# A change to a kernel

A Trainium2 kernel in raw Bass. Each change is traced through the code before it is run; then its result is given, and at the end why.

## The inputs

From the reference program:

~~~python
D_MODEL = 1024
BATCH = 1
SEQ = 128
DEPTH = 2
DEC_BATCH = 1
DEC_SEQ = 256
PAST_LEN = 128
GRID_W = 64
Q_BLOCK = 128
ROPE_BASE = 10000.0
NORM_EPS = 1e-6
DIFF_HEADS = 4
DIFF_QK_DIM = 32
DIFF_V_DIM = 2 * DIFF_QK_DIM
MLA_HEADS = 4
MLA_Q_RANK = 256
MLA_KV_RANK = 128
MLA_NOPE_DIM = 64
MLA_ROPE_DIM = 32
MLA_V_DIM = 64
GQA_HEADS = 8
GQA_KV_HEADS = 2
GQA_HEAD_DIM = 64
GQA_GROUP = GQA_HEADS // GQA_KV_HEADS
MIX_WIDTH = DIFF_HEADS * DIFF_V_DIM + MLA_HEADS * MLA_V_DIM + GQA_HEADS * GQA_HEAD_DIM
IN_SIZES = (DIFF_HEADS * 2 * DIFF_QK_DIM, DIFF_HEADS * 2 * DIFF_QK_DIM, DIFF_HEADS * DIFF_V_DIM,
            MLA_Q_RANK, MLA_KV_RANK, MLA_ROPE_DIM,
            GQA_HEADS * GQA_HEAD_DIM, GQA_KV_HEADS * GQA_HEAD_DIM, GQA_KV_HEADS * GQA_HEAD_DIM)
PEER_HEADS = 8
PEER_N_KEYS = 128
PEER_N_EXPERTS = PEER_N_KEYS * PEER_N_KEYS
PEER_KEY_DIM = 256
PEER_TOPK = 16
PEER_BLOCK = 128
kernel_name = "hybrid_diffusion_peer_trunk_step"
~~~

The reference program's inputs, by name, type and shape:

~~~text
x_prompt: float32 [1, 128, 1024]
x_sample: float32 [1, 256, 1024]
c: float32 [1, 1024]
cache_diff_k: float32 [1, 2, 128, 4, 2, 32]
cache_diff_v: float32 [1, 2, 128, 4, 64]
cache_mla_ckv: float32 [1, 2, 128, 128]
cache_mla_krope: float32 [1, 2, 128, 32]
cache_gqa_k: float32 [1, 2, 128, 2, 64]
cache_gqa_v: float32 [1, 2, 128, 2, 64]
c_ctx: float32 [1024]
w_mod: float32 [2, 1024, 6144]
b_mod: float32 [2, 6144]
w_in: float32 [2, 1024, 1952]
diff_lambda: float32 [2, 4, 32]
diff_subln_g: float32 [2, 64]
mla_q_norm_g: float32 [2, 256]
mla_kv_norm_g: float32 [2, 128]
mla_w_uq: float32 [2, 256, 384]
mla_w_ukv: float32 [2, 128, 512]
gqa_q_norm_g: float32 [2, 64]
gqa_k_norm_g: float32 [2, 64]
w_out: float32 [2, 1024, 1024]
ln1_g: float32 [2, 1024]
ln1_b: float32 [2, 1024]
ln2_g: float32 [2, 1024]
ln2_b: float32 [2, 1024]
peer_wq: float32 [2, 1024, 2048]
peer_keys: float32 [2, 8, 2, 128, 128]
peer_u: float32 [2, 16384, 1024]
peer_v: float32 [2, 16384, 1024]
~~~

## The kernel

This version passes the check below. Parts that the changes do not touch are left out, as marked.

~~~python
import itertools
import math
from contextlib import ExitStack
import concourse.bass as bass
from concourse import mybir
F32 = mybir.dt.float32
I32 = mybir.dt.int32
U32 = mybir.dt.uint32
ALU = mybir.AluOpType
ACT = mybir.ActivationFunctionType
X = mybir.AxisListType.X
P = 128
D = 1024
KT = D // P
L = 2
PAST = 128
GRID_W = 64
EPS = 1e-6
ALPHA = (2 * L) ** 0.25
N_EXP = 128 * 128
TOPK = 16
R_HEADS = 8
SLOTS = R_HEADS * TOPK
AQ, AK, AV, CQ, CKV, KR, GQ, GK, GV, WIN = 0, 256, 512, 768, 1024, 1152, 1184, 1696, 1824, 1952
CA_K, CA_V, CA_CKV, CA_KR, CA_GK, CA_GV, CA_N = 0, 256, 512, 640, 672, 800, 928
G_Q, G_K, G_SUB, G_KV, G_CQ, G_N = 0, 64, 128, 192, 320, 576
WT = 2048 + 256
IN_T = 8
IN_C = WIN // IN_T
OUT_T = 4
WQ_T = 8
MOD_T = 4
UQ_N = 384
UKV_N = 512
MATS = 20
SCALE = [32 ** -0.5] * 8 + [96 ** -0.5] * 4 + [64 ** -0.5] * 8
RING = 15
WRING = 3
HALF = SLOTS // 2
PART = SLOTS // 4
TOKS = P // PART
STRIP = PART * PART // TOKS
GELU_C = (2 / math.pi) ** 0.5
RROWS = 2
BLOCKS = {"P": (0,), "S": (1, 2)}
KEYS = {"P": 1, "S": 3}
KV = 3840
AREA = KV + 4224
def lambda_init(l):
    return 0.8 - 0.6 * math.exp(-0.3 * l)
COST = {"mod": 2.8, "madd": 1.3, "cols": 1.5, "ln1": 5.5, "h_t": 2.5, "win": 6.8, "prep": (1.2, 7, 2.6, 3), "k_t": 2, "q_t": 4, "q_rope": 1.5,
        "qm_t": 1, "cache_t": 2, "kv_mla": 5, "heads": 2, "mix": 1, "wout": 3.6, "ln_x": (2.5, 5.2, 2.5),
        "ln_h": 5.2, "route": 1.5, "topk": 4.7, "pick": (4.4, 6.5, 4.4, 6.5), "fin": (1.3, 6.5, 2.5), "idx_t": 1}
def cost_of(x):
    c = COST[x[0]]
    return c[x[4]] if type(c) is tuple else c
PREP_PIECES = {"P": 2, "S": 4}
HEAD_TURNS = 3
WIN_ORDER = (3, 4, 5, 6, 7, 0, 1, 2)
def ln1_steps(l, s, b):
    return [("ln1", l, s, b, 0), ("h_t", l, s, b, 0)]
def win_steps(l, s):
    out = []
    for n in WIN_ORDER:
        out.append(("win", l, s, n, 0))
        if n == 4:
            out += [("prep", l, s, b, 0) for b in BLOCKS[s]]
        if n == 7:
            out += [("prep", l, s, b, i) for b in BLOCKS[s] for i in range(1, max(PREP_PIECES[s] - 1, 2))]
    if s == "S":
        out += [("prep", l, s, b, 3) for b in BLOCKS[s]]
    return out
def key_steps(l, s):
    out = [("k_t", l, s, b, 0) for b in BLOCKS[s]]
    if s == "S":
        out += [("cache_t", l, s, 0, 0)]
    return out + [("kv_mla", l, s, 0, 0)]
def block_steps(l, s, b):
    out = [("q_t", l, s, b, 0), ("q_rope", l, s, b, 0), ("qm_t", l, s, b, 0)]
    out += [("heads", l, s, b, i) for i in range(MATS + HEAD_TURNS)]
    out += [("mix", l, s, b, 0), ("h_t", l, s, b, 1)]
    out += [("wout", l, s, b, n) for n in range(OUT_T)]
    out += [("ln_x", l, s, b, i) for i in range(3)] + [("ln_h", l, s, b, 0), ("h_t", l, s, b, 2)]
    for n in range(WQ_T + 1):
        out += [("route", l, s, b, n)]
        if n >= 2:
            out += [("topk", l, s, b, n - 2)]
        if n - 2 == R_HEADS // 2 - 1:
            out += [("pick", l, s, b, i) for i in (0, 1)]
        if n == WQ_T - 1:
            out += [("idx_t", l, s, b, 0)]
    return out + [("topk", l, s, b, R_HEADS - 1)] + [("pick", l, s, b, i) for i in (2, 3)] + [("idx_t", l, s, b, 1)]
def mod_steps(l, rows_=range(6)):
    return [("mod", l, "", row, c) for row in rows_ for c in range(MOD_T)]
def fill(steps, fillers, after):
    out, todo, due = [], list(fillers), 0
    for x in steps:
        out.append(x)
        due += after.get(x[0], 0)
        out += todo[:int(due)]
        todo, due = todo[int(due):], due % 1
    return out + todo
BEHIND = 4
LEAD = PART + 2 * BEHIND
BLEND = "u" * LEAD + ("vvvv" + "uuuu") * ((SLOTS - LEAD) // 4) + "v" * (SLOTS - (SLOTS - LEAD))
H_BACK = 96
PACE = {"u": 0.5, "v": 1.0}
def weave(l, b, side, beside=()):
# ... lines 109 to 113 left out
    def gathers_to(n):
        while sum(count.values()) < n:
            at = sum(count.values())
            kind = BLEND[at]
            k = count[kind]
            run = len(BLEND[at:n]) - len(BLEND[at:n].lstrip(kind))
            if kind == "v":
                run = -(-run // 4) * 4
            run = min(run, k // PART * PART + PART - k)
            if kind == "u" and acts_due:
                run = min(run, acts_due[0] - k)
            out.append((kind, l, "", b, (k, run)))
            count[kind] += run
            if acts_due and (count["u"] == acts_due[0] or kind == "v" and count["u"] == SLOTS):
                out.append(("act", l, "", b, acts_due.pop() // PART - 1))
            if kind == "u" and count[kind] % PART == 0:
                out.append(("gelu", l, "", b, count[kind] // PART - 1))
                acts_due.append(count[kind] + BEHIND)
    gathers_to(4)
    for x in side:
        out.append(x)
        done += 0 if x in beside else cost_of(x)
        gathers_to(4 + sum(w <= ahead[-1] * done / cost + 1e-6 for w in ahead[1:]))
    gathers_to(2 * SLOTS)
    return out
def fins(l, b):
    return [("fin", l, "", b, i) for i in range(3)]
def early_mod(x):
    return x[0] == "mod" and (x[1] == 0 or x[3] < 4)
def plan():
    p, s1, s2 = ln1_steps(0, "P", 0), ln1_steps(0, "S", 1), ln1_steps(0, "S", 2)
    win = win_steps(0, "P")
    first = mod_steps(0, (1, 0))
    steps = [("cond", 0, "", 0, 0)] + first[:2] + p[:1] + first[2:] + [("madd", 0, "", 0, 0), ("cols", 0, "", 0, 0)] + p[1:]
    steps += win[:1] + s1[:1] + win[1:5] + s1[1:] + s2[:1] + win[5:9] + s2[1:] + win[9:]
    prompt = key_steps(0, "P") + block_steps(0, "P", 0)
    mix, norm = prompt.index(("mix", 0, "P", 0, 0)), prompt.index(("ln_h", 0, "P", 0, 0))
    cut = prompt.index(("pick", 0, "P", 0, 1)) + 1
    project = prompt.index(("wout", 0, "P", 0, OUT_T - 1)) + 1
    rest = mod_steps(0, (5,)) + mod_steps(1, range(4))
    steps += fill(prompt[:mix], mod_steps(0, (2,)) + [("madd", 0, "", 0, 1)] + mod_steps(0, (3, 4)) + rest[:2],
                  {"k_t": 1, "kv_mla": 1, "q_t": 1, "qm_t": 2, "heads": 0.45})
    steps += prompt[mix:project] + [("madd", 0, "", 0, 2), ("cols", 0, "", 0, 1)] + fill(prompt[project:norm], rest[2:7], {"ln_x": 2})
    steps += fill(prompt[norm:cut], rest[7:] + [("madd", 0, "", 0, 3), ("cols", 1, "", 0, 0)], {"route": 1, "pick": 4})
    sample = win_steps(0, "S")
    project = [x for x in sample if x[0] == "win"]
    search = fill(prompt[cut:], project, {"topk": 1, "pick": 2})
    steps += weave(0, 0, search + [x for x in sample if x[0] != "win"] + key_steps(0, "S") + block_steps(0, "S", 1), project)
    steps += weave(0, 1, fins(0, 0) + block_steps(0, "S", 2) + mod_steps(1, (4, 5)) + [("cols", 1, "", 0, 1)])
    steps += weave(0, 2, fins(0, 1) + ln1_steps(1, "P", 0) + win_steps(1, "P") + key_steps(1, "P") + block_steps(1, "P", 0))
    steps += weave(1, 0, fins(0, 2) + ln1_steps(1, "S", 1) + ln1_steps(1, "S", 2) + win_steps(1, "S") + key_steps(1, "S")
                   + block_steps(1, "S", 1))
    steps += weave(1, 1, fins(1, 0) + block_steps(1, "S", 2))
    steps += weave(1, 2, fins(1, 1)) + fins(1, 2)
    return with_h(steps)
def with_h(steps):
    for i in range(3 * L):
        l, b = divmod(i, 3)
        at = next(j for j, x in enumerate(steps) if x[0] == "h_t" and x[1] == l and x[3:] == (b, 2))
        if i > 0:
            was = divmod(i - 1, 3)
            at = max(at, next(j for j, x in enumerate(steps) if x[0] == "v" and (x[1], x[3]) == was and x[4][0] >= H_BACK))
        assert at < steps.index(("u", l, "", b, (0, 4)))
        steps = steps[:at + 1] + [("h_b", l, "", b, 0)] + steps[at + 1:]
    return steps
def rows_wanted(x):
    kind, l, s, b, e = x
    st = {"P": 0, "S": 1}.get(s, int(b > 0))
    return tuple(16 * l + (2 * r + st if r < 6 else 6 + r) for r in
                 {("ln_x", 0): (2,), ("ln_x", 2): (6, 7), ("fin", 0): (5,), ("fin", 2): (8, 9)}.get((kind, e), ()))
def with_rows(steps):
    def after(i, x):
        kind, l, s, b, e = x
        if kind == "fin":
            return i - 2 if e == 0 else steps.index((kind, l, s, b, 0))
        return steps.index({0: ("wout", l, s, b, OUT_T - 2), 2: ("ln_x", l, s, b, 0)}[e])
    put, released = {}, []
    for i, x in enumerate(steps):
        for j in rows_wanted(x):
            mods = [m for m, y in enumerate(steps) if y[0] == "mod" and y[1] == j // 16 and y[3] == j % 16 // 2]
            if mods and early_mod(steps[mods[-1]]):
                mods = [next(m for m, y in enumerate(steps) if y[0] == "madd" and m > mods[-1])]
            at = max([after(i, x)] + mods[-1:]) + 1
            assert at <= i and (len(released) < RROWS or released[-RROWS] < at), (x, j)
            released.append(i)
            put.setdefault(at, []).append(("row", x[1], "", 0, j))
    return [y for i, x in enumerate(steps) for y in put.get(i, []) + [x]]
STEPS = with_rows(plan())
MODS = [x for x in STEPS if x[0] == "mod"]
EARLY = sum(early_mod(x) for x in MODS)
SUMS = sum(x[0] == "madd" for x in STEPS)
MOD_RING = RING // 2
assert all(early_mod(x) for x in MODS[:EARLY])
def route_banks(e, mm):
    return (mm + 1, mm) if e == 1 else (mm, mm + (e < WQ_T))
def banks_used(x):
    kind, l, s, i, e = x
    if early_mod(x):
        return 0, 0
    if kind == "heads":
        return int(e < MATS), int(2 <= e < MATS + 2)
    if kind == "route":
        return (e < WQ_T) + (e > 0), 0
    return {"idx_t": (0, 1), "act": (0, 1), "cond": (0, 1), "mod": (1, 0), "cols": (1, 0), "row": (2, 0), "h_t": (0, 2), "win": (1, 0), "k_t": (0, 2), "q_t": (1, 2), "qm_t": (0, 1),
            "cache_t": (0, 2), "kv_mla": (4 + KEYS.get(s, 0), 0), "wout": (1, 0)}.get(kind, (0, 0))
def walk():
    mm = t = slot = 0
    for x in STEPS:
        yield x, mm, t, slot
        a, b = banks_used(x)
        mm, t = mm + a, t + b
        if x[0] in "uv":
            slot += x[4][1]
GATHERS = [(x[0], (3 * x[1] + x[3]) * SLOTS + x[4][0] + i) for x in STEPS if x[0] in "uv" for i in range(x[4][1])]
def column(i):
    return i // PART * PART + i % 4 * (PART // 4) + i % PART // 4
def load_plan():
    at = list(enumerate(STEPS))
    tiles = []
    for i, (kind, l, s, b, e) in at:
        if kind == "mod" and not early_mod((kind, l, s, b, e)):
            tiles.append([("mod", l, MOD_T * b + e), i, i])
        if kind == "win":
            tiles.append([("win", l, b), i, i])
        if kind == "kv_mla":
            tiles.append([("ukv", l, 0), i, i])
        if kind == "q_t":
            tiles.append([("uq", l, 0), i, i])
        if kind == "wout":
            tiles.append([("wout", l, e), i, i])
        if kind == "route" and e < WQ_T:
            tiles.append([("wq", l, e), i, i + 1])
        if kind == "route" and e > 0:
            tiles[-1 - (e < WQ_T)][2] = i
    out = []
    for n, (what, first, last) in enumerate(tiles):
        issue = tiles[n - WRING][2] + 1 if n >= WRING else 0
        assert issue <= first, (what, issue, first)
        out.append((issue, first, "tile", n, what))
    for l in range(L):
        ends = [i for i, x in at if x[0] == "heads" and x[1] == l - 1 and x[3] == 2]
        out.append((max(ends) + 2 if ends else 0, max(ends) + 3 if ends else len(STEPS), "cache", l, ("cache", l)))
    return sorted(out, key=lambda x: (x[0], x[1])), tiles
def trunk_program(nc, t_in, t_out):
    with ExitStack() as ctx:
        def sb(name, shape, dt=F32):
            return ctx.enter_context(nc.sbuf_tensor(name, shape, dt))
        def ps(name, shape):
            return ctx.enter_context(nc.psum_tensor(name, shape, F32))
        def sem(name):
            return ctx.enter_context(nc.semaphore(name))
# ... lines 265 to 267 left out
        x = sb("x", [P, 3, D])
        hT = sb("hT", [P, KT, 3 * P])
        wide = sb("wide", [P, 4096])
        tok = sb("tok", [P, D])
# ... lines 272 to 282 left out
        row_sum = sb("row_sum", [P, MATS])
        csp = sb("csp", [P, KT, 62])
        mods = sb("mods", [P, D])
        mod_t = sb("mod_t", [P, L, 2, KT, 4])
        sel = sb("sel", [P, 32])
        plus = sb("plus", [P, 8])
# ... lines 289 to 302 left out
        ob = ps("ob", [P, 512])
        def cut(t, at, shape):
            n = int(math.prod(shape))
            v = t[:, at:at + n]
            if len(shape) == 2:
                v = v.rearrange("p (a b) -> p a b", b=shape[1])
            if len(shape) == 3:
                v = v.rearrange("p (a b c) -> p a b c", b=shape[1], c=shape[2])
            return v
        def proj(b):
            j = max(b - 1, 0)
            return wide[:, j * WIN:(j + 1) * WIN]
        def part(l, b):
            return (3 * l + b) % 2
        def views(first, last, *shapes):
            out, at = [], first
            for shape in shapes:
                out.append(cut(area, at, shape))
                at += int(math.prod(shape))
            assert at <= last, (at, last)
            return out
# ... lines 324 to 335 left out
        def mod_slot(k):
            i = k % MOD_RING
            return expert[:, 2 * i:2 * i + 2, :].rearrange("p a d -> p (a d)")
# ... lines 339 to 351 left out
        mm_full = sem("mm_full")
        mm_free = sem("mm_free")
        t_full = sem("t_full")
        t_free = sem("t_free")
# ... lines 356 to 386 left out
        def counter():
            seen = {}
            def count(name, n=1):
                seen[name] = seen.get(name, 0) + n
                return seen[name]
            return count
# ... lines 393 to 432 left out
        def _(pool):
            table = t_in["experts"].rearrange("e (h d) -> (e h) d", h=2)
            pool.memset(mods[:], 0.0).then_inc(mods_zero, 1)
            for k, (_, l, _, row, c) in enumerate(MODS[:EARLY]):
                if k >= MOD_RING:
                    pool.wait_ge(mod_full, k - MOD_RING + 1)
                pool.dma_start(mod_slot(k), t_in["w_mod"][l, MOD_T * row + c]).then_inc(mod_landed[k % MOD_RING], 16)
                if k == 1:
                    pool.memset(csp[:], 0.0).then_inc(mods_zero, 1)
# ... lines 442 to 446 left out
            for (kind, l, s, b, e), mm, t, slot in walk():
# ... lines 448 to 452 left out
                for k in range(k0, k0 + n):
# ... lines 454 to 457 left out
                    if kind == "v" and k % HALF == 0:
                        pool.wait_ge(t_free, at_idx[l, b, k // HALF] + 1)
                    if g >= RING:
                        was, i = GATHERS[g - RING]
                        pool.wait_ge(dot_ready if was == "u" else slot_done, i + 1)
                    if kind == "u":
                        at = eidx[:, part(l, b), k:k + 1]
# ... lines 465 to 469 left out
        def _(pe):
            n = counter()
            tile = sums = 0
            begun = set()
            def mm_bank(u):
                if u >= 2:
                    pe.wait_ge(mm_free, u - 1)
                return mmb[u % 2]
            def t_bank(u):
                if u >= 1:
                    pe.wait_ge(t_free, u)
                return trb
            def weights():
                nonlocal tile
                pe.wait_ge(w_in_slot[tile % WRING], 16 * (tile // WRING + 1))
                tile += 1
                return wt[:, (tile - 1) % WRING, :]
            for (kind, l, s, b, e), mm, t, slot in walk():
                B = BLOCKS.get(s, ())
                NB, KB = len(B), KEYS.get(s, 0)
                K = KB * P
                j = max(b - 1, 0)
                cols = slice(j * P, (j + 1) * P)
                if kind == "cond":
                    pe.wait_ge(cond_in, 32)
                    pe.wait_ge(cond_silu, 1)
                    pe.transpose(t_bank(t)[:, 0:16], cond_rows, ident[0:16, 0:16]).then_inc(t_full, 1)
                if kind == "mod":
                    k = n("mods") - 1
                    early = early_mod((kind, l, s, b, e))
                    if k == 0:
                        pe.wait_ge(t_free, 1)
                    if early:
                        if sums > 0:
# ... lines 504 to 506 left out
                        begun.add(e // 2)
                    else:
                        bank = mm_bank(mm)
                        w, at_c, fresh = weights(), 0, True
                    at = 30 - 16 * l - 2 * b
                    for kt in range(KT):
                        q = 32 * (kt % 4)
                        m = pe.matmul((acc if early else bank)[q:q + 32, at_c:at_c + 256], csp[:, kt, at:at + 32],
                                      w[:, kt * 256:(kt + 1) * 256],
                                      start=fresh and kt < 4, stop=kt >= 4, skip_group_check=True)
                    m.then_inc(mod_full if early else mm_full, 1)
                if kind == "madd":
                    sums += 1
                    begun = set()
                if kind == "cols":
                    pe.wait_ge(mods_summed, sums)
                    if n("mods", 0) > EARLY:
                        pe.wait_ge(mod_added, n("mods", 0) - EARLY)
                    bank = mm_bank(mm)
                    at = 16 * l + 6 * e
                    for kt in range(KT):
                        m = pe.matmul(bank[:, 4 * kt:4 * kt + 4], mods[:, kt * P:(kt + 1) * P], sel[:, at:at + 4],
                                      start=True, stop=True)
                    m.then_inc(mm_full, 1)
                if kind == "row":
                    pe.wait_ge(mods_summed, sums)
                    if n("mods", 0) > EARLY:
                        pe.wait_ge(mod_added, n("mods", 0) - EARLY)
                    for half in range(2):
                        pe.matmul(mm_bank(mm + half)[:], sel[:, e:e + 1].to_broadcast([P, P]),
                                  mods[:, half * 512:half * 512 + 512], start=True, stop=True).then_inc(mm_full, 1)
                if kind == "h_t":
                    pe.wait_ge(tok_ready, n("tok"))
                    src = tok[:]
                    for half in range(2):
                        bank = t_bank(t + half)
                        for q in range(4):
                            c = 4 * half + q
                            m = pe.transpose(bank[:, q * P:(q + 1) * P], src[:, c * P:(c + 1) * P], ident[:])
                        m.then_inc(t_full, 1)
                if kind == "win":
                    if b == WIN_ORDER[0]:
                        pe.wait_ge(t_free, t)
                    bank = mm_bank(mm)
                    w = weights()
                    for jj in range(NB):
                        for kt in range(KT):
                            m = pe.matmul(bank[:, jj * 256:jj * 256 + IN_C], hT[:, kt, B[jj] * P:(B[jj] + 1) * P],
                                          w[:, kt * IN_C:(kt + 1) * IN_C], start=kt == 0, stop=kt == KT - 1)
                    m.then_inc(mm_full, 1)
                if kind == "wout":
                    if e == 0:
                        pe.wait_ge(t_free, t)
                    bank = mm_bank(mm)
                    w = weights()
                    for kt in range(KT):
                        m = pe.matmul(bank[:, 0:256], hT[:, kt, b * P:(b + 1) * P], w[:, kt * 256:(kt + 1) * 256],
                                      start=kt == 0, stop=kt == KT - 1)
                    m.then_inc(mm_full, 1)
                if kind == "k_t":
                    pe.wait_ge(prep_done, n("prep"))
                    pe.wait_ge(mm_free, mm)
                    p = proj(b)
                    bank = t_bank(t)
                    for q, c in enumerate((AK, AK + P, GK, CKV)):
                        m = pe.transpose(bank[:, q * P:(q + 1) * P], p[:, c:c + P], ident[:])
                    m.then_inc(t_full, 1)
                    bank = t_bank(t + 1)
                    pe.transpose(bank[0:96, 0:P], p[:, KR - 64:GQ], ident[:]).then_inc(t_full, 1)
                if kind == "q_t":
                    p = proj(b)
                    bank = t_bank(t)
                    for q, c in enumerate((AQ, AQ + P, CQ, CQ + P)):
                        m = pe.transpose(bank[:, q * P:(q + 1) * P], p[:, c:c + P], ident[:])
                    m.then_inc(t_full, 1)
                    bank = t_bank(t + 1)
                    for q in range(4):
                        m = pe.transpose(bank[:, q * P:(q + 1) * P], p[:, GQ + q * P:GQ + (q + 1) * P], ident[:])
                    m.then_inc(t_full, 1)
                    w = weights()
                    bank = mm_bank(mm)
                    pe.wait_ge(t_free, t + 1)
                    for c in range(2):
                        m = pe.matmul(bank[:, 0:UQ_N], cqT[:, c, :], w[:, c * UQ_N:(c + 1) * UQ_N],
                                      start=c == 0, stop=c == 1)
                    m.then_inc(mm_full, 1)
                if kind == "qm_t":
                    if s == "S":
                        pe.wait_ge(roped, n("roped"))
                    else:
                        pe.wait_ge(mm_free, mm)
                    bank = t_bank(t)
# ... lines 599 to 609 left out
                if kind == "kv_mla":
                    pe.wait_ge(t_free, t)
                    ukv = weights()[:, 0:UKV_N].rearrange("p (h c) -> p h c", h=4)
                    for h in range(4):
                        bank = mm_bank(mm + h)
                        pe.matmul(bank[0:64, 0:K], ukv[:, h, 0:64], ckvT[:, 0:K], start=True, stop=True
                                  ).then_inc(mm_full, 1)
                    for kb in range(KB):
                        bank = mm_bank(mm + 4 + kb)
                        pe.matmul(bank[:, 0:256], ckvT[:, kb * P:(kb + 1) * P], ukv[:, :, 64:128], start=True, stop=True
                                  ).then_inc(mm_full, 1)
                if kind == "heads":
                    if e == 0:
                        pe.wait_ge(mm_free, mm)
                        pe.wait_ge(t_free, t)
                        at_mm, at_t = {}, {}
                    def scores(m, u):
# ... lines 627 to 638 left out
                    def turns(m, u):
                        bank = t_bank(u)
                        pe.wait_ge(mm_free, at_mm[m] + 1)
                        for kb in range(KB):
                            tr = pe.transpose(bank[:, kb * P:(kb + 1) * P], E[:, m % 2, kb * P:(kb + 1) * P], ident[:])
                        tr.then_inc(t_full, 1)
                        at_t[m] = u
                    def values(m, kb):
                        own = kb < NB
                        src = proj(B[kb]) if own else cache
                        if m < 8:
                            c = (AV if own else CA_V) + 64 * (m // 2)
                        elif m < 12:
                            return vm[:, kb, 64 * (m - 8):64 * (m - 7)]
                        else:
                            c = (GV if own else CA_GV) + 64 * ((m - 12) // 4)
                        return src[:, c:c + 64]
                    def outputs(m):
                        if m % 8 == 0:
                            pe.wait_ge(o_free, n("obank") - 1)
                        pe.wait_ge(t_free, at_t[m] + 1)
                        for kb in range(KB):
                            o = pe.matmul(ob[:, (m % 8) * 64:(m % 8) * 64 + 64],
                                          ET[:, m % 2, kb * P:(kb + 1) * P], values(m, kb),
                                          start=kb == 0, stop=kb == KB - 1)
                        if m % 8 == 7 or m == MATS - 1:
                            o.then_inc(o_full, 1)
# ... lines 666 to 671 left out
                if kind == "route":
                    if e == 0:
                        pe.wait_ge(t_free, t)
                        at_wq = {}
                    at_q, at_s = route_banks(e, mm)
                    def queries():
                        bank = mm_bank(at_q)
                        w = weights()
                        for i in range(2):
                            for kt in range(KT):
                                m = pe.matmul(bank[:, i * P:(i + 1) * P], w[:, kt * 256 + i * P:kt * 256 + (i + 1) * P],
                                              hT[:, kt, b * P:(b + 1) * P], start=kt == 0, stop=kt == KT - 1)
                        m.then_inc(mm_full, 1)
                        at_wq[e] = at_q, w
                    def scored():
                        use, w = at_wq[e - 1]
                        bank = mm_bank(at_s)
                        pe.wait_ge(mm_free, use + 1)
                        for i in range(2):
                            m = pe.matmul(bank[:, i * P:(i + 1) * P], qT[:, (e - 1) % 2, i, :],
                                          w[:, 2048 + i * P:2048 + (i + 1) * P], start=True, stop=True)
                        m.then_inc(mm_full, 1)
                    if e == 1:
                        scored()
# ... lines 696 to 710 left out
                if kind == "h_b":
                    pe.wait_ge(t_free, t)
                    if 3 * l + b > 0:
                        pe.wait_ge(dot_ready, SLOTS * (3 * l + b))
                    for kt in range(KT):
                        pe.transpose(hb[:, kt * P:(kt + 1) * P], hT[:, kt, b * P:(b + 1) * P], ident[:]).then_inc(h_placed, 1)
                if kind == "v":
                    k0, cnt = e
# ... lines 719 to 738 left out
        def _(act):
            n = counter()
            def link(ins):
                ins.then_inc(a_seq, 1)
                act.wait_ge(a_seq, n("a_seq"))
            def mm_copy(dst, src_of, u):
                act.wait_ge(mm_full, n("mm_full"))
                act.activation(dst, src_of(mmb[u % 2]), ACT.Copy).then_inc(mm_free, 1)
            def weigh(src, buf):
                for q in range(TOKS):
                    rows_ = slice(PART * q, PART * q + PART)
                    act.activation(strip[rows_, buf, :, q:STRIP:32 + TOKS],
                                   src[rows_, q:P:TOKS].rearrange("p (i c) -> p i c", i=4), ACT.Copy).then_inc(strip_part, 1)
                act.wait_ge(strip_part, n("strip_part", TOKS))
                act.sem_inc(strip_ready, 1)
            def t_wait(u):
                act.wait_ge(t_full, n("t_full"))
                return trb
# ... lines 757 to 759 left out
            for (kind, l, s, b, e), mm, t, slot in walk():
                B = BLOCKS.get(s, ())
                NB, KB = len(B), KEYS.get(s, 0)
                K = KB * P
                j = max(b - 1, 0)
                cols = slice(j * P, (j + 1) * P)
                if kind == "cond":
                    bank = t_wait(t)
                    act.wait_ge(mods_zero, 2)
                    act.activation(csp[:, :, 30:32], bank[:, 0:16].rearrange("p (s c) -> p c s", s=2), ACT.Copy
                                   ).then_inc(t_free, 1)
                if (kind, l, b, e) == ("h_t", 0, 1, 0):
                    act.wait_ge(lam_dots, 2 * L)
                    act.activation(small[:, 8:8 + 2 * L], small[:, 0:2 * L], ACT.Exp).then_inc(lam_exp, 1)
                if kind == "mod" and not early_mod((kind, l, s, b, e)):
                    n("mm_full")
                    act.wait_ge(mod_added, n("mods"))
                    if mm > 0:
                        act.wait_ge(mm_free, mm)
                    act.sem_inc(mm_free, 1)
                if kind == "row":
                    k = n("rows") - 1
                    if k >= RROWS:
                        act.wait_ge(rows_used, k - RROWS + 1)
                    for half in range(2):
                        mm_copy(rows[:, k % RROWS, half * 512:half * 512 + 512], lambda bk: bk[:], mm + half)
                if kind == "cols":
                    mm_copy(mod_t[:, l, e], lambda bk: bk[:, 0:4 * KT].rearrange("p (a c) -> p a c", c=4), mm)
                    at_cols[l, e] = mm
                if kind == "h_t" and e != 1:
                    act.wait_ge(mm_free, at_cols[l, e // 2] + 1)
                    c = mod_t[:, l, e // 2]
                    st = int(b > 0)
                    for half in range(2):
                        bank = t_wait(t + half)
                        for q in range(4):
                            kt = 4 * half + q
                            m = act.activation(hT[:, kt, b * P:(b + 1) * P], bank[:, q * P:(q + 1) * P], ACT.Identity,
                                               bias=c[:, kt, st:st + 1], scale=c[:, kt, 2 + st:3 + st])
                        m.then_inc(t_free, 1)
                if kind == "h_t" and e == 1:
                    for half in range(2):
                        bank = t_wait(t + half)
                        act.activation(hT[:, 4 * half:4 * half + 4, b * P:(b + 1) * P],
                                       bank[:].rearrange("p (a c) -> p a c", a=4), ACT.Copy).then_inc(t_free, 1)
                if kind == "win":
                    if b == WIN_ORDER[0] and s == "S":
                        act.wait_ge(kv_stored, n("kv_out", 0))
                    dst = wide[:, 0:NB * WIN].rearrange("p (j c) -> p j c", j=NB)[:, :, b * IN_C:(b + 1) * IN_C]
                    mm_copy(dst, lambda bk: bk[:, 0:NB * 256].rearrange("p (j c) -> p j c", j=NB)[:, :, 0:IN_C], mm)
                if kind == "prep" and e == PREP_PIECES[s] - 1:
                    n("prep_out")
                if kind == "k_t":
                    bank = t_wait(t)
                    act.activation(kdT[:, :, cols], bank[:, 0:256].rearrange("p (a c) -> p a c", a=2), ACT.Copy)
                    act.activation(kgT[:, cols], bank[:, 256:384], ACT.Copy)
                    act.activation(ckvT[:, cols], bank[:, 384:512], ACT.Copy).then_inc(t_free, 1)
                    bank = t_wait(t + 1)
                    for h in range(4):
                        m = act.activation(kmT[64:96, h, cols], bank[64:96, 0:P], ACT.Copy)
                    m.then_inc(t_free, 1)
                if kind == "q_t":
                    routed = n("routed", 2) - 2
                    if routed > 0:
                        act.wait_ge(idx_ready, routed)
                    bank = t_wait(t)
                    act.activation(qdT, bank[:, 0:256].rearrange("p (a c) -> p a c", a=2), ACT.Copy, scale=SCALE[0])
                    act.activation(cqT, bank[:, 256:512].rearrange("p (a c) -> p a c", a=2), ACT.Copy).then_inc(t_free, 1)
                    bank = t_wait(t + 1)
                    act.activation(qgT, bank[:].rearrange("p (a c) -> p a c", a=4), ACT.Copy, scale=SCALE[-1]
                                   ).then_inc(t_free, 1)
                    mm_copy(qm, lambda bk: bk[:, 0:UQ_N], mm)
                if kind == "qm_t":
                    bank = t_wait(t)
                    act.activation(qmT[0:96], bank[0:96, :].rearrange("p (a c) -> p a c", a=4), ACT.Copy,
                                   scale=SCALE[8]).then_inc(t_free, 1)
                if kind == "cache_t":
                    kc = slice(2 * P, 3 * P)
                    bank = t_wait(t)
                    act.activation(kdT[:, :, kc], bank[:, 0:256].rearrange("p (a c) -> p a c", a=2), ACT.Copy)
                    act.activation(kgT[:, kc], bank[:, 256:384], ACT.Copy)
                    act.activation(ckvT[:, kc], bank[:, 384:512], ACT.Copy).then_inc(t_free, 1)
                    bank = t_wait(t + 1)
                    for h in range(4):
                        m = act.activation(kmT[64:96, h, kc], bank[64:96, 0:P], ACT.Copy)
                    m.then_inc(t_free, 1)
                if kind == "kv_mla":
                    for h in range(4):
# ... lines 848 to 850 left out
                if kind == "heads":
                    def turned(m, u):
                        bank = t_wait(u)
                        act.activation(ET[:, m % 2, 0:K], bank[:, 0:K], ACT.Copy).then_inc(t_free, 1)
                    if e == 0:
                        at_mm = {}
# ... lines 857 to 876 left out
                    def scored():
                        head = n("head") - 1
                        if head >= 2:
                            act.wait_ge(topk_done, head - 1)
                        mm_copy(rs[:, (e - 1) % 2], lambda bk: bk[:, 0:256].rearrange("p (i c) -> p i c", i=2), at_s)
# ... lines 882 to 891 left out
                if kind == "idx_t":
# ... lines 893 to 895 left out
                    for q in range(TOKS):
                        rows_ = slice(PART * q, PART * q + PART)
                        m = act.activation(eidx_t[rows_, part(l, b), HALF * e:HALF * e + HALF],
                                           bank[rows_, q:2 * P:TOKS], ACT.Copy, bias=1.0)
                    m.then_inc(t_free, 1)
                if kind == "gelu":
                    act.wait_ge(tanh_in, 4 * (3 * l + b) + e + 1)
# ... lines 903 to 914 left out
        def _(v):
            n = counter()
            def link(ins):
                ins.then_inc(v_seq, 1)
                v.wait_ge(v_seq, n("v_seq"))
            def inv_sqrt(dst, src, scale):
                w = src.shape[-1]
                link(v.tensor_scalar(newton[:, 0:w], src, scale, EPS, ALU.mult, ALU.add))
                newton_steps(dst)
            def newton_steps(dst):
                w = dst.shape[-1]
                val, t = newton[:, 0:w], newton[:, 12:12 + w]
                link(v.tensor_scalar(t.bitcast(U32), val.bitcast(U32), 1, None, ALU.logical_shift_right))
                link(v.tensor_scalar(dst.bitcast(U32), t.bitcast(U32), -1.0, float(0x5F3759DF), ALU.mult, ALU.add))
                for _ in range(3):
                    link(v.tensor_tensor(t, dst, dst, ALU.mult))
                    link(v.scalar_tensor_tensor(out=t, in0=t, scalar=-0.5, in1=val, op0=ALU.mult, op1=ALU.mult))
                    link(v.scalar_tensor_tensor(out=dst, in0=t, scalar=1.5, in1=dst, op0=ALU.add, op1=ALU.mult))
            def normed(dst, src):
                for c in range(2):
                    link(v.bn_stats(small[:, 16 + 6 * c:22 + 6 * c], src[:, c * 512:(c + 1) * 512]))
                link(v.bn_aggr(small[:, 28:30], small[:, 16:28]))
                inv_sqrt(small[:, 30:31], small[:, 29:30], 1.0)
                link(v.tensor_scalar(dst, src, small[:, 28:29], small[:, 30:31], ALU.subtract, ALU.mult))
            def squares(p, c0, c1, dst):
                link(v.tensor_tensor_reduce(t1[:, 0:c1 - c0], p[:, c0:c1], p[:, c0:c1], 1.0, 0.0,
                                            ALU.mult, ALU.add, dst))
            def rms(p, c0, c1, g0, l, scale):
                link(v.scalar_tensor_tensor(out=p[:, c0:c1], in0=p[:, c0:c1], scalar=scale,
                                            in1=gain[:, l, g0:g0 + c1 - c0], op0=ALU.mult, op1=ALU.mult))
            def head_squares(p, heads):
                w = heads * 64
                link(v.tensor_tensor(t1[:, 0:w], p, p, ALU.mult))
                link(v.tensor_reduce(small[:, 34:34 + heads], t1[:, 0:w].rearrange("p (h d) -> p h d", d=64), X, ALU.add))
            def head_rms(p, heads, gains):
                p3 = p.rearrange("p (h d) -> p h d", d=64)
                link(v.tensor_tensor(p3, p3, small[:, 34:34 + heads].unsqueeze(2).to_broadcast([P, heads, 64]), ALU.mult))
                for h0, h1, g in gains:
                    link(v.tensor_tensor(p3[:, h0:h1], p3[:, h0:h1], g.unsqueeze(1).to_broadcast([P, h1 - h0, 64]),
                                         ALU.mult))
            def rotate(p3, groups, half, table):
                w = 2 * half
                cos, sin = table[:, 0:w], table[:, w:2 * w]
                a = t1[:, 0:groups * w].rearrange("p (g w) -> p g w", w=w)
                c = t2[:, 0:groups * w].rearrange("p (g w) -> p g w", w=w)
                link(v.tensor_tensor(a, p3, cos.unsqueeze(1).to_broadcast([P, groups, w]), ALU.mult))
                link(v.tensor_tensor(c[:, :, 0:half], p3[:, :, half:w],
                                     sin[:, 0:half].unsqueeze(1).to_broadcast([P, groups, half]), ALU.mult))
                link(v.tensor_tensor(c[:, :, half:w], p3[:, :, 0:half],
                                     sin[:, half:w].unsqueeze(1).to_broadcast([P, groups, half]), ALU.mult))
                link(v.tensor_tensor(p3, a, c, ALU.add))
            def row():
                k = n("row") - 1
                v.wait_ge(mm_free, at_row[k] + 2)
                return rows[:, k % RROWS, :]
# ... lines 970 to 987 left out
            def lambdas():
                v.wait_ge(const_in, 16 * N_CONST)
                for l in range(L):
                    for i in range(2):
                        v.tensor_tensor_reduce(t1[:, 64 * l + 32 * i:64 * l + 32 * i + 32],
                                               dlam[:, l, 64 * i:64 * i + 32], dlam[:, l, 64 * i + 32:64 * i + 64], 1.0,
                                               0.0, ALU.mult, ALU.add, small[:, 2 * l + i:2 * l + i + 1]
                                               ).then_inc(lam_dots, 1)
                    link(v.tensor_scalar(gain[:, l, G_SUB:G_KV], gain[:, l, G_SUB:G_KV], 1.0 - lambda_init(l), None,
                                         ALU.mult))
            def lambda_ends():
                v.wait_ge(lam_exp, 1)
                for l in range(L):
                    link(v.tensor_scalar(neglam[:, l:l + 1], small[:, 9 + 2 * l:10 + 2 * l],
                                         small[:, 8 + 2 * l:9 + 2 * l], -lambda_init(l), ALU.subtract, ALU.add))
            full = 0
            for (kind, l, s, b, e), mm, t, slot in walk():
                B = BLOCKS.get(s, ())
                NB, KB = len(B), KEYS.get(s, 0)
                K = KB * P
                p = proj(b) if kind == "prep" else None
                full += banks_used((kind, l, s, b, e))[0] if kind != "heads" else 0
                if kind == "mod" and not early_mod((kind, l, s, b, e)):
                    k = n("late") - 1
                    cs_ = slice(e * 256, e * 256 + 256)
                    v.wait_ge(mm_full, full)
                    if k > 0:
                        v.wait_ge(mod_added, k)
                    v.tensor_tensor(mods[:, cs_], mods[:, cs_], mmb[mm % 2][:, 0:256], ALU.add).then_inc(mod_added, 1)
                if kind == "mod" and early_mod((kind, l, s, b, e)):
                    n("early")
                if kind == "madd":
                    v.wait_ge(mod_full, n("early", 0))
                    if full > 0:
                        v.wait_ge(mm_full, full)
                    v.tensor_tensor(mods[:], mods[:], acc[:], ALU.add).then_inc(mods_summed, 1)
                    v.wait_ge(mods_summed, n("sums"))
                if kind == "row":
                    at_row.append(mm)
                if (kind, l, b, e) == ("prep", 0, 0, 0):
                    lambdas()
                if (kind, l, b, e) == ("ln1", 0, 2, 0):
                    lambda_ends()
                if kind == "ln1":
                    v.wait_ge(t_free, t)
                    if l == 0:
                        v.wait_ge(x_in if b > 0 else xp_in, 32 if b > 0 else 16)
                    normed(tok[:], x[:, b, :])
                    v.sem_inc(tok_ready, 1)
                    n("tok")
                if kind == "win":
                    at_win[b] = mm
                if kind == "prep":
                    if e != 2:
                        v.wait_ge(mm_free, at_win[{0: 4, 1: 7, 3: 2}[e]] + 1)
                    at = 58 + 2 * max(b - 1, 0)
                    two = small[:, at:at + 2]
                    if e == 0:
                        squares(p, CQ, CKV, two[:, 0:1])
                        squares(p, CKV, KR, two[:, 1:2])
                    if e == 1:
                        head_squares(p[:, GQ:GV], 10)
                        link(v.tensor_scalar(newton[:, 0:1], two[:, 0:1], 1.0 / (CKV - CQ), EPS, ALU.mult, ALU.add))
                        link(v.tensor_scalar(newton[:, 1:2], two[:, 1:2], 1.0 / (KR - CKV), EPS, ALU.mult, ALU.add))
                        link(v.tensor_scalar(newton[:, 2:12], small[:, 34:44], 1.0 / 64, EPS, ALU.mult, ALU.add))
                        newton_steps(small[:, 32:44])
                        rms(p, CQ, CKV, G_CQ, l, small[:, 32:33])
                        rms(p, CKV, KR, G_KV, l, small[:, 33:34])
                        head_rms(p[:, GQ:GV], 10, ((0, 8, gain[:, l, G_Q:G_K]), (8, 10, gain[:, l, G_K:G_SUB])))
                    tb = rope[:, max(b - 1, 0), :]
                    if e == 2:
                        rotate(p[:, GQ:GV].rearrange("p (g w) -> p g w", w=64), 10, 32, tb[:, 64:192])
                    if e == 3:
                        rotate(p[:, AQ:AV].rearrange("p (g w) -> p g w", w=32), 16, 16, tb[:, 0:64])
                        rotate(p[:, KR:GQ].rearrange("p (g w) -> p g w", w=32), 1, 16, tb[:, 0:64])
                    if e == PREP_PIECES[s] - 1:
                        v.sem_inc(prep_done, 1)
                if kind == "q_rope" and s == "S":
                    v.wait_ge(mm_free, mm)
                    rotate(qm.rearrange("p (h d) -> p h d", d=96)[:, :, 64:96], 4, 16, rope[:, b - 1, 0:64])
                    v.sem_inc(roped, 1)
                if kind == "heads":
# ... lines 1070 to 1077 left out
                    for m0 in {11: (0,), 19: (8,), 22: (16,)}.get(e, ()):
# ... lines 1079 to 1081 left out
                        link(v.reciprocal(small[:, 46:46 + cnt], row_sum[:, m0:m0 + cnt]))
                        dst = od if m0 == 0 else tok[:, 64 * (m0 - 4):64 * (m0 - 4 + cnt)]
                        v.tensor_tensor(dst.rearrange("p (h d) -> p h d", d=64),
                                        ob[:, 0:64 * cnt].rearrange("p (h d) -> p h d", d=64),
# ... lines 1086 to 1102 left out
                if kind == "ln_x":
                    y = tok[:]
                    if e == 0:
                        v.wait_ge(mm_free, mm)
                        link(v.tensor_tensor(y, y, row(), ALU.mult))
                        link(v.scalar_tensor_tensor(out=y, in0=x[:, b, :], scalar=ALPHA, in1=y,
                                                    op0=ALU.mult, op1=ALU.add))
# ... lines 1110 to 1148 left out
                if kind == "pick":
# ... lines 1150 to 1153 left out
                    if e == 0 and at_idx_t is not None:
                        v.wait_ge(t_free, at_idx_t + 1)
                    if i == 0:
                        v.tensor_copy(i16f[:, h0:h0 + nh],
# ... lines 1158 to 1189 left out
                if kind == "u":
                    k0, cnt = e
                    if k0 == 0:
                        v.wait_ge(h_placed, KT * (3 * l + b + 1))
                    for k in range(k0, k0 + cnt):
                        g = slot + k - k0
# ... lines 1196 to 1208 left out
                if kind == "act":
                    if at_act_t is not None:
                        v.wait_ge(t_free, at_act_t + 1)
                    at_act_t = t
                    v.wait_ge(tanh_out, use + 1)
# ... lines 1214 to 1237 left out
N_CONST = 4
_OUTS = (("y_prompt", (P, D)), ("y_sample", (2 * P, D)), ("diff_k", (L, P, 256)), ("diff_v", (L, P, 256)),
         ("mla_ckv", (L, P, 128)), ("mla_krope", (L, P, 32)), ("gqa_k", (L, P, 128)), ("gqa_v", (L, P, 128)))
def _tiled(w, width):
    import numpy as np
    layers, rows, cols = w.shape
    v = w.reshape(layers, rows // P, P, cols // width, width)
    return np.ascontiguousarray(v.transpose(0, 3, 2, 1, 4)).reshape(layers, cols // width, P, rows // P * width)
def _rotary():
    import numpy as np
    f = np.float32
    t = np.arange(2 * P)
    out = []
    for dim in (32, 64):
        n = dim // 4
        inv = f(10000.0) ** (-np.arange(n, dtype=f) / f(n))
        ang = np.concatenate([(t // GRID_W).astype(f)[:, None] * inv, (t % GRID_W).astype(f)[:, None] * inv], axis=-1)
        c, s = np.cos(ang), np.sin(ang)
        out += [c, c, -s, s]
    return np.ascontiguousarray(np.concatenate(out, axis=-1).reshape(2, P, 192).transpose(1, 0, 2), dtype=f)
def kernel(x_prompt, x_sample, c, cache_diff_k, cache_diff_v, cache_mla_ckv, cache_mla_krope,
# ... lines 1259 to 1264 left out
    A = np.asarray
# ... lines 1266 to 1272 left out
    arrays = {
        "ident": np.eye(P, dtype=np.float32),
        "iota": np.tile(np.arange(TOPK, dtype=np.float32), (P, 1)),
# ... lines 1276 to 1284 left out
        "w_win": _tiled(A(w_in), IN_C),
# ... lines 1286 to 1295 left out
    t_in = {k: nc.dram_tensor(f"in_{k}", v.shape, F32, kind="ExternalInput").ap() for k, v in arrays.items()}
    t_out = {k: nc.dram_tensor(f"out_{k}", shape, F32, kind="ExternalOutput").ap() for k, shape in _OUTS}
# ... lines 1298 to 1305 left out
~~~

## The check

Each version is built for the chip and then run in the instruction-level simulator with its race detector on. The run must end, and the outputs must be finite and agree with the reference within bounds. A version can fail by a data race, a semaphore race, a deadlock, NaN or inf, wrong values, a read of memory that it has not written, or a refusal by the build. The simulator fills memory that was never written with NaN and refuses most reads of bytes that still belong to an earlier tile.

## Change 1, to the kernel above

~~~diff
--- before.py
+++ after.py
@@ -48,7 +48,7 @@
 AREA = KV + 4224
 def lambda_init(l):
     return 0.8 - 0.6 * math.exp(-0.3 * l)
-COST = {"mod": 2.8, "madd": 1.3, "cols": 1.5, "ln1": 5.5, "h_t": 2.5, "win": 6.8, "prep": (1.2, 7, 2.6, 3), "k_t": 2, "q_t": 4, "q_rope": 1.5,
+COST = {"mod": 2.8, "madd": 1.3, "cols": 1.5, "ln1": 5.5, "h_t": 2.5, "win": 3.4, "prep": (1.2, 7, 2.6, 3), "k_t": 2, "q_t": 4, "q_rope": 1.5,
         "qm_t": 1, "cache_t": 2, "kv_mla": 5, "heads": 2, "mix": 1, "wout": 3.6, "ln_x": (2.5, 5.2, 2.5),
         "ln_h": 5.2, "route": 1.5, "topk": 4.7, "pick": (4.4, 6.5, 4.4, 6.5), "fin": (1.3, 6.5, 2.5), "idx_t": 1}
 def cost_of(x):
@@ -62,7 +62,7 @@
 def win_steps(l, s):
     out = []
     for n in WIN_ORDER:
-        out.append(("win", l, s, n, 0))
+        out += [("win", l, s, n, j) for j in range(len(BLOCKS[s]))]
         if n == 4:
             out += [("prep", l, s, b, 0) for b in BLOCKS[s]]
         if n == 7:
@@ -214,7 +214,9 @@
         return int(e < MATS), int(2 <= e < MATS + 2)
     if kind == "route":
         return (e < WQ_T) + (e > 0), 0
-    return {"idx_t": (0, 1), "act": (0, 1), "cond": (0, 1), "mod": (1, 0), "cols": (1, 0), "row": (2, 0), "h_t": (0, 2), "win": (1, 0), "k_t": (0, 2), "q_t": (1, 2), "qm_t": (0, 1),
+    if kind == "win":
+        return int(e == len(BLOCKS[s]) - 1), 0
+    return {"idx_t": (0, 1), "act": (0, 1), "cond": (0, 1), "mod": (1, 0), "cols": (1, 0), "row": (2, 0), "h_t": (0, 2), "k_t": (0, 2), "q_t": (1, 2), "qm_t": (0, 1),
             "cache_t": (0, 2), "kv_mla": (4 + KEYS.get(s, 0), 0), "wout": (1, 0)}.get(kind, (0, 0))
 def walk():
     mm = t = slot = 0
@@ -233,8 +235,10 @@
     for i, (kind, l, s, b, e) in at:
         if kind == "mod" and not early_mod((kind, l, s, b, e)):
             tiles.append([("mod", l, MOD_T * b + e), i, i])
+        if kind == "win" and e == 0:
+            tiles.append([("win", l, b), i, i])
         if kind == "win":
-            tiles.append([("win", l, b), i, i])
+            tiles[-1][2] = i
         if kind == "kv_mla":
             tiles.append([("ukv", l, 0), i, i])
         if kind == "q_t":
@@ -545,15 +549,15 @@
                             m = pe.transpose(bank[:, q * P:(q + 1) * P], src[:, c * P:(c + 1) * P], ident[:])
                         m.then_inc(t_full, 1)
                 if kind == "win":
-                    if b == WIN_ORDER[0]:
+                    if b == WIN_ORDER[0] and e == 0:
                         pe.wait_ge(t_free, t)
-                    bank = mm_bank(mm)
-                    w = weights()
-                    for jj in range(NB):
-                        for kt in range(KT):
-                            m = pe.matmul(bank[:, jj * 256:jj * 256 + IN_C], hT[:, kt, B[jj] * P:(B[jj] + 1) * P],
-                                          w[:, kt * IN_C:(kt + 1) * IN_C], start=kt == 0, stop=kt == KT - 1)
-                    m.then_inc(mm_full, 1)
+                    if e == 0:
+                        win_bank, w_win = mm_bank(mm), weights()
+                    for kt in range(KT):
+                        m = pe.matmul(win_bank[:, e * 256:e * 256 + IN_C], hT[:, kt, B[e] * P:(B[e] + 1) * P],
+                                      w_win[:, kt * IN_C:(kt + 1) * IN_C], start=kt == 0, stop=kt == KT - 1)
+                    if e == NB - 1:
+                        m.then_inc(mm_full, 1)
                 if kind == "wout":
                     if e == 0:
                         pe.wait_ge(t_free, t)
@@ -802,7 +806,7 @@
                         bank = t_wait(t + half)
                         act.activation(hT[:, 4 * half:4 * half + 4, b * P:(b + 1) * P],
                                        bank[:].rearrange("p (a c) -> p a c", a=4), ACT.Copy).then_inc(t_free, 1)
-                if kind == "win":
+                if kind == "win" and e == NB - 1:
                     if b == WIN_ORDER[0] and s == "S":
                         act.wait_ge(kv_stored, n("kv_out", 0))
                     dst = wide[:, 0:NB * WIN].rearrange("p (j c) -> p j c", j=NB)[:, :, b * IN_C:(b + 1) * IN_C]
@@ -1035,7 +1039,7 @@
                     normed(tok[:], x[:, b, :])
                     v.sem_inc(tok_ready, 1)
                     n("tok")
-                if kind == "win":
+                if kind == "win" and e == NB - 1:
                     at_win[b] = mm
                 if kind == "prep":
                     if e != 2:
~~~

### Trace

1. The hunks in order.
 - `COST["win"]` goes from 6.8 to 3.4, which changes only the pacing in `weave`.
 - `win_steps` emits one step per block: `e` = 0 for P, `e` = 0 and 1 for S.
 - `banks_used` counts the mm bank of a win on the last `e` only.
 - `load_plan` appends the win tile at `e == 0` and sets `tiles[-1][2] = i` on every win step.
 - PE takes `win_bank` and `w_win` at `e == 0`, writes columns `e*256 : e*256+244`, and increments `mm_full` at `e == NB - 1`.
 - ACT copies the bank into `wide` on the last `e`.
 - VectorE records `at_win[b]` on the last `e`.

2. Stream P. NB = 1, so every win has `e == 0 == NB - 1`. `banks_used` gives 1, one `mm_full` increment follows, and ACT and VectorE act on that same step. The slices `win[:1]`, `win[1:5]`, `win[5:9]` in `plan` index the list of `win_steps(0, "P")`, whose length is unchanged. For P the emitted instructions match the old ones; cost 3.4 shifts only gather pacing.

3. Stream S, layer 1. `win_steps(1, "S")` enters `weave` as a plain sequence, so the two halves are adjacent apart from `u`, `v`, `gelu` and `act` entries (and `row` entries that `with_rows` might place). `banks_used` gives the first four kinds no mm bank. Here the bank stays reserved in effect.

4. Stream S, layer 0. Question: can an mm user fall between the halves? `project` holds the 16 win steps and `search = fill(prompt[cut:], project, {"topk": 1, "pick": 2})`. `cut` follows `pick 1`, which comes after route 5. So `prompt[cut:]` is route 6, topk 4, route 7, topk 5, idx_t 0, route 8, topk 6, topk 7, pick 2, pick 3, idx_t 1. One filler goes after each topk, two after each pick:
 - route 6, topk 4, **win 3 e0**, route 7, topk 5, **win 3 e1**, idx_t 0, route 8, topk 6, win 4 e0, topk 7, win 4 e1, pick 2, win 5 e0, win 5 e1, pick 3, win 6 e0, win 6 e1, idx_t 1, then the rest.
 So route 7 sits between the halves of win 3. The halves of win 4 are split only by topk 7, which has no mm bank in `banks_used`.

5. Bank numbers there. Let win 3 e0 see mm = u. `banks_used` returns `int(0 == 1)` = 0, so route 7 also sees mm = u. `route_banks(7, u)` = (u, u+1), and `(e < WQ_T) + (e > 0)` = 2, so win 3 e1 sees u+2. Taking u even:
 - win 3 e0: `mm_bank(u)` waits `mm_free >= u-1`, writes `mmb[0][:, 0:244]`, no increment.
 - route 7 `queries`: `mm_bank(u)` is `mmb[0]` again, writes `[:, 0:256]` with `start=kt == 0`, `mm_full` becomes u+1.
 - route 7 `scored`: `mm_bank(u+1)` waits `mm_free >= u`, then `mm_free >= use + 1` with `use` the query bank of route 6, which is below u. It writes `mmb[1]`, `mm_full` becomes u+2.
 - win 3 e1: writes `mmb[0][:, 256:500]` through the kept `win_bank`, `mm_full` becomes u+3.
 Block 1's projection in columns 0:244 is overwritten by route queries.

6. What ACT then reads. The win copy runs with mm = u+2, hence `mmb[0]`, over `bk[:, 0:NB * 256]` cut to 244 columns per block. Its first half is route 7's query result, put into `wide` for block 1, columns `3*IN_C : 4*IN_C`. Those are finite wrong values on every schedule, if the run gets that far.

7. Order of the e1 write. Before the change each win called `mm_bank(mm)`, which for u+2 would wait `mm_free >= u+1`, the release of bank use u. At `e == 1` the new code calls neither `mm_bank` nor `weights()`. The strongest printed PE wait before it is `mm_free >= u`. Evacuation of use u is what raises `mm_free` to u+1. So the e1 matmuls write `mmb[0]` while ACT may still be reading query columns 0:256 from that same bank.

8. Could something else order them? topk 5 gives PE no bank in `banks_used` and no printed PE step. The `t_free >= t` wait of a win is guarded by `e == 0`. `weave` may add gathers; its start is 40 `u` entries by BLEND, and no `u` handler is printed on PE. The first `act` is due only after 36 dots, and topk 5 is early in a very long side list. Route lines and part of `weave` are left out, so an unseen wait is not guessed at. PE queue order does not help, since the other party is ACT. The columns are disjoint, but the Trainium skill's PSUM page states that collisions go by bank and 32-partition quadrant, and a TensorE write against a ScalarE read at disjoint columns still raises the error. Both accesses use all four quadrants. Nothing printed orders this pair.

9. Tile records. Before route 7 the list ends wq 6, win 3; route 7 appends wq 7 and `tiles[-2][2] = i` ends win 3 at route 7. Win 3 e1 then sets `tiles[-1][2]`, which belongs to wq 7. So win 3's recorded last use precedes its true one. The tile three later is win 5 (wq 7, win 4, win 5), whose issue is route 7 + 1, into the `wt` slot that win 3 e1 still reads. The load's wait lines are left out, so whether this is also unordered stays open. The assertion `issue <= first` holds for win 4, win 5 and win 6, as every recorded last is before those steps.

10. Counts for a hang. Uses u, u+1, u+2 each get one `mm_full` increment and one ACT evacuation; `walk` serves all engines with the same mm. VectorE's `full` adds the same `banks_used`. `at_win[3]` = u+2 is the copy's real use. No wait lacks its increment.

11. Legality. A 244-column fp32 output starting at column 256 ends at 500, inside a 512-column bank. No new buffer or dtype appears, so the build has no printed reason to refuse.

12. Weighing. Two faults come from route 7 landing inside win 3: an unordered PE write against an ACT read of one bank, and overwritten projection values. The missing wait follows from program structure, and a race detector meets it at win 3 e1, before any output can be compared. The wrong values are certain but seen later. The forecast is a data race of the PSUM bank kind, with wrong values as the alternative if the detector stays silent.

Verdict before the run: it fails with a data race (chance of passing: 3 in 100).

### Result

The version failed with a data race.

~~~text
PsumBankConflict: PSUM bank conflict (core 0): Activation READ(mmb0) and the earlier PE WRITE(mmb0) both use PSUM bank 2, partitions 0-31, and nothing orders them: the earlier instruction is PE instruction #737 and engine Activation is only synchronized with PE instructions through #727.
Prior Instruction I-7557 :  PE Matmult out=[dt.float32@mmb0_set+256:[[512, 128], [1, 244]]] in=[dt.float32@wt_set+1708:[[6912, 128], [1, 244]], dt.float32@hT_set+2944:[[3072, 128], [1, 128]]] start_tensor_calc=False stop_tensor_calc=True tile_size=(128, 128) tile_position=(0, 0)  update:S[mm_full]++1
Current Instruction I-13435 : ACT Activation wait:S[mm_full]>=41 out=[dt.float32@area_set+4096:[[8064, 128], [1, 256]]] in=[dt.float32@mmb0_set:[[512, 128], [1, 256]], 0, 1, 0] func=ActivationFunctionType.Copy  update:S[mm_free]++1
~~~

## Trying a fix

Step 7 found it: PE #737 writes `mmb0` from column 256, with `hT_set+2944` (block 2, `kt` 7), so it is win 3 e1; the Activation read of 256 columns is route 7's query copy. Step 4's split pair must be placed whole, two fillers per former one.

~~~diff
--- before.py
+++ after.py
@@ -158,5 +158,5 @@
     sample = win_steps(0, "S")
     project = [x for x in sample if x[0] == "win"]
-    search = fill(prompt[cut:], project, {"topk": 1, "pick": 2})
+    search = fill(prompt[cut:], project, {"topk": 2, "pick": 4})
     steps += weave(0, 0, search + [x for x in sample if x[0] != "win"] + key_steps(0, "S") + block_steps(0, "S", 1), project)
     steps += weave(0, 1, fins(0, 0) + block_steps(0, "S", 2) + mod_steps(1, (4, 5)) + [("cols", 1, "", 0, 1)])
~~~

Four topk and two pick steps now place 2 and 4 halves each, all 16, every pair adjacent. No route falls inside a pair, so the kept bank, the tile record and the release wait agree again; this also cures the overwritten columns. Layer 1 pairs can be parted only by steps without an mm bank. The remaining risk is the halved cost of the P wins, which moves gathers in layer 1, and left-out lines; it seems small. Chance of passing: 88 in 100.

The patched version passed the check.

The pass confirms that placing layer 0's pairs whole removes the fault; the patched version was not run on a chip. The patch cures: route 7's queries now take another bank use than win 3. The second half of a layer 0 S win can no longer be placed apart; layer 1 keeps its split. "moves gathers in layer 1" is false: `weave(0, 2, ...)` moves layer 0's gathers among layer 1 P steps. Adjacency still rests on the two rates, with no assertion.

## Why change 1 failed

Disjoint columns do not help. The deciding rule, given in the message and in the Trainium skill's PSUM page, goes by bank and quadrant.

In the kernel before change 1 each S win took its bank anew through `mm_bank(mm)`, wrote both blocks and signalled in one step.

A chip would be harmed: a collision corrupts the read, and block 1's columns are overwritten by queries anyway (not run).

The trace in hindsight. Steps 4 and 7 and the bank numbers of step 5 decided it and hold. The message's count fits an even u, as step 5 assumed: 40 uses outside `heads` and 20 in it make u = 60. Step 5's values of `mm_full` are false: uses in `heads` do not raise it, so route 7's queries bring it to 41, as the wait `mm_full>=41` shows, and not to u+1 = 61. Step 10 likewise passes over that VectorE's `full` leaves `heads` out. Step 12 put the report at win 3 e1; in the run that write came first, and the detector reported the race at Activation's later read. The result confirms what step 8 could only assume about left-out lines. Step 9's early reload of the `wt` slot rested on unprinted waits and stays unsettled (not run); the patched version has neither that lifetime error nor the overwrite, since the halves of each layer 0 S win are adjacent again. Step 3 mentioned `row` entries between halves without following them up; the printed `with_rows` puts none there in the patched version, though nothing asserts it.

To carry over. When one step that holds a PSUM bank is split in two, expand the real step order and see whether another bank user lands between the halves. If one does, the step order must be changed so that the halves are adjacent, as in the patch, or the bank must stay reserved from the first half until after the second, or each half must take and signal a bank use of its own. A wait before the second half alone would order its writes after the read, but would not save the first half's columns.
